# A change to a kernel

A Trainium2 kernel in raw Bass. Each change is traced through the code before it is run; then its result is given, and at the end why.

## The inputs

From the reference program:

~~~python
D_MODEL = 1024
BATCH = 1
SEQ = 512
DEPTH = 1
CONV_GROUPS = 8
ATTN_HEADS = 8
HEAD_DIM = D_MODEL // (CONV_GROUPS + ATTN_HEADS)
CONV_WIDTH = CONV_GROUPS * HEAD_DIM
ATTN_WIDTH = ATTN_HEADS * HEAD_DIM
MIX_WIDTH = CONV_WIDTH + ATTN_WIDTH
IN_WIDTH = 3 * CONV_WIDTH + 3 * ATTN_WIDTH
CONV_K = 3
MOBA_BLOCK = 256
MOBA_TOPK = 3
ATTN_Q_CHUNK = 64
PEER_HEADS = 8
PEER_NKEYS = 128
PEER_N_EXPERTS = PEER_NKEYS * PEER_NKEYS
PEER_DKEY = 256
PEER_TOPK = 16
PEER_TOKEN_CHUNK = 128
NORM_EPS = 1e-6
NEG_INF = -1e30
kernel_name = "hybrid_conv_moba_peer_block"
_drawn_inputs = setup_inputs
def setup_inputs(seed: int = 0) -> dict:
    key = jax.random.key(seed)
    ks = jax.random.split(key, 16)
    D = D_MODEL
    def nrm(k, shape, scale):
        return jax.random.normal(k, shape, jnp.float32) * scale
    return {
        "x": nrm(ks[0], (BATCH, SEQ, D), 1.0),
        "c": nrm(ks[1], (BATCH, D), 1.0),
        "ada_w": nrm(ks[2], (DEPTH, D, 6 * D), 0.5 * D ** -0.5),
        "ada_b": nrm(ks[3], (DEPTH, 6 * D), 0.02),
        "mix_pre_gain": 1.0 + nrm(ks[4], (DEPTH, D), 0.02),
        "mix_post_gain": 1.0 + nrm(ks[5], (DEPTH, D), 0.02),
        "w_in": nrm(ks[6], (DEPTH, D, IN_WIDTH), D ** -0.5),
        "conv_w": nrm(ks[7], (DEPTH, CONV_K, CONV_WIDTH), CONV_K ** -0.5),
        "group_gain": 1.0 + nrm(ks[8], (DEPTH, MIX_WIDTH), 0.02),
        "w_out": nrm(ks[9], (DEPTH, MIX_WIDTH, D), MIX_WIDTH ** -0.5),
        "ffn_pre_gain": 1.0 + nrm(ks[10], (DEPTH, D), 0.02),
        "ffn_post_gain": 1.0 + nrm(ks[11], (DEPTH, D), 0.02),
        "peer_wq": nrm(ks[12], (DEPTH, D, PEER_HEADS * PEER_DKEY), D ** -0.5),
        "peer_keys": nrm(ks[13], (DEPTH, PEER_HEADS, 2, PEER_NKEYS, PEER_DKEY // 2), (PEER_DKEY // 2) ** -0.5),
        "peer_u": nrm(ks[14], (DEPTH, PEER_N_EXPERTS, D), D ** -0.5),
        "peer_v": nrm(ks[15], (DEPTH, PEER_N_EXPERTS, D), D ** -0.5),
    }
def setup_inputs(seed=0):
    import zlib
    import numpy as np
    out = dict(_drawn_inputs(seed))
    spreads = {}
    factors = {}
    for name, (base, spread) in spreads.items():
        noise = np.random.default_rng([zlib.crc32(name.encode()), seed]).standard_normal(out[name].shape)
        drawn = base * np.exp(spread * noise) if base else spread * noise
        out[name] = __import__('jax').numpy.asarray(drawn.astype(out[name].dtype))
    for name, factor in factors.items():
        out[name] = (out[name] * factor).astype(out[name].dtype)
    return out
~~~

## The kernel

This version passes the check below. Parts that the changes do not touch are left out, as marked.

~~~python
from contextlib import ExitStack
import numpy as np
import concourse.bass as bass
from concourse import mybir
from concourse.alu_op_type import AluOpType as ALU
ACT = mybir.ActivationFunctionType
F32 = mybir.dt.float32
F16 = mybir.dt.float16
BF16 = mybir.dt.bfloat16
U32 = mybir.dt.uint32
AX = mybir.AxisListType
P = 128
D = 1024
T = 512
KC = D // P
TT = T // P
# ... lines 17 to 20 left out
NK = 128
K16 = 16
NE = NK
# ... lines 24 to 26 left out
W_SCALE = 256.0
G_SCALE = 64.0
UNSCALE = 1.0 / W_SCALE
Y_UNSCALE = 1.0 / (W_SCALE * G_SCALE)
PG1, PG1P, PGG, PG2, PG2P, PB, PCW = 0, 8, 16, 24, 32, 40, 88
NPAR = 88 + 3 * NCONV
SH1, SC1, GT1, SH2, SC2, GT2 = (8 * j for j in range(6))
# ... lines 34 to 38 left out
for _j in range(12):
    PAIRS += [("win", 2 * _j), ("ada", 16 + 2 * _j)]
for _j in range(4):
    PAIRS += [("wout", 2 * _j), ("ada", 40 + 2 * _j)]
# ... lines 43 to 48 stand in the diff
PAIR_AT = {p: n for n, p in enumerate(PAIRS)}
ADA_SEEN = {}
_n = 0
for _p, (_kind, _i) in enumerate(PAIRS):
# ... lines 53 to 55 left out
UNITS = TT * PH
# ... lines 57 to 60 left out
NV_S0 = SPLIT0["v"]
class Chain:
    def __init__(self, eng, sem):
        self.eng, self.sem, self.base, self.n = eng, sem, 0, 0
# ... lines 65 to 72 stand in the diff
    def enter(self, it, steps):
        self.start, self.base, self.n = self.n, it * steps + self.n, 0
    def leave(self, steps, times):
        assert self.n == steps, (self.n, steps)
        self.base, self.n = 0, self.start + steps * times
def build(nc, xT, c_row, par, ada, win, wout, wq, keys, u, v, out):
    a_dram = nc.dram_tensor("act_spill", (NE, P, T), F32, kind="Internal").ap()
    g_dram = nc.dram_tensor("gate_spill", (T // GBLK, P, NK, GBLK), F32, kind="Internal").ap()
    with ExitStack() as ctx:
        def sb(name, shape, dt=F32):
            return ctx.enter_context(nc.sbuf_tensor(name, shape, dt))
        def sem(name):
            return ctx.enter_context(nc.semaphore(name))
        bank = [ctx.enter_context(nc.psum_tensor(f"bank{b}", [P, 512], F32)) for b in range(8)]
        stage = sb("stage", [P, SLOTS, 2, 1024])
        w_hi = sb("w_hi", [P, RING, KC, P], F16)
        w_lo = sb("w_lo", [P, RING, KC, P], F16)
        x_sb = sb("x_sb", [P, KC, T])
# ... lines 91 to 94 left out
        par_sb = sb("par_sb", [P, NPAR])
        mod = sb("mod", [P, 48])
        amul = sb("amul", [P, 2, KC])
# ... lines 98 to 103 stand in the diff
        ident = sb("ident", [P, P])
        ident_bf = sb("ident_bf", [P, P], BF16)
        mask_bf = sb("mask_bf", [P, P], BF16)
        iota_f = sb("iota_f", [P, P], F16)
        iota16 = sb("iota16", [P, K16])
        eps_sb = sb("eps_sb", [P, 1])
        keys_sb = sb("keys_sb", [P, 2 * PH, NK])
        silu_c = keys_sb[:, 0:KC, :].rearrange("p h n -> p (h n)")
        pq = sb("pq", [P, 2, T])
        def carve(at, shape):
# ... lines 114 to 116 left out
            if len(shape) > 1:
                v_ = v_.rearrange(f"p ({names}) -> p {names}", **{f"a{j}": s for j, s in enumerate(shape)})
# ... lines 119 to 125 left out
        v_tok, at = carve(at, (TT, 512))
# ... lines 127 to 131 left out
        gate_buf, _ = carve(0, (2, NK, GBLK))
# ... lines 133 to 140 left out
        y_first = norm_tmp[:, 0, :]
        y_f, at = carve(at, (KC, T))
        assert at <= 16384
        y16 = y_sb[:, :, :].rearrange("p a b -> p (a b)").bitcast(F16).rearrange("p (a b) -> p a b", a=KC)
        y_hi, y_lo = y16[:, :, 0:T], y16[:, :, T:2 * T]
# ... lines 146 to 153 stand in the diff
        cand = sb("cand", [P, 256])
        cand2 = sb("cand2", [P, 256])
        best_v = sb("best_v", [P, K16])
        best_p = sb("best_p", [P, K16], U32)
        rank = sb("rank", [P, 2, 2, K16], U32)
        onehot16 = sb("onehot16", [P, 2, 2, 256])
        sel_i = y_sb[:, 6:8, :]
        sel_v = sb("sel_v", [P, UNITS * K16])
        sel_sum = sb("sel_sum", [P, UNITS])
        idxT = keys_sb[:, :, :].rearrange("p h n -> p (h n)").rearrange("p (a t) -> p a t", a=4)
        gateT = pq[:, 0, :]
        gate16 = pq[:, 1, 0:T // 2].bitcast(F16)
# ... lines 166 to 178 left out
        s_evac = [sem(f"tile_evacuated{j}") for j in range(2)]
        s_c = sem("c_in")
        s_silu = sem("silu_ready")
        s_ada = sem("mod_column_ready")
# ... lines 183 to 188 stand in the diff
        s_rused = sem("rstd_used")
        s_xr = sem("x_rstd_ready")
        s_act32 = sem("act32_ready")
# ... lines 192 to 206 left out
        s_ps = [sem(f"peer_scores_ready{j}") for j in range(2)]
        s_psr = [sem(f"peer_scores_read{j}") for j in range(2)]
# ... lines 209 to 228 left out
        s_ysum = sem("y_bank_summed")
        s_fin0 = sem("y_first_evacuated")
# ... lines 231 to 236 left out
        PRIMED = 1
        TWO_FREE = 2
        block = ctx.enter_context(nc.Block())
        def apart(eng):
            eng.sem_inc(s_apart, 1)
        def landed(eng, kind, i):
            p = PAIR_AT[(kind, i - i % 2)]
            eng.wait_ge(s_stage[p % SLOTS], 16 * (p // SLOTS + 1))
            return stage[:, p % SLOTS, i % 2, :]
        def landed8(eng, pair0, it, j):
            eng.wait_ge(s_stage[j // 2 % SLOTS], it * 16 + 16 * (pair0 // SLOTS + j // 8 + 1))
            return stage[:, j // 2 % SLOTS, j % 2, :]
        @block.sync
        def _(sp):
            sp.dma_start(par_sb[:, :], par).then_inc(s_par, 16)
            sp.dma_start(silu_c, c_row.to_broadcast([P, D])).then_inc(s_c, 16)
            sp.dma_start(x_sb[:, :, :], xT).then_inc(s_x, 16)
            src = {"ada": ada, "win": win, "wout": wout}
            def load_pair(slot, chunks):
                sp.dma_start(stage[:, slot, :, :], chunks.rearrange("n p f -> p n f")).then_inc(s_stage[slot], 16)
            def freed(p):
                kind, i = PAIRS[p]
                if kind == "ada":
                    sp.wait_ge(s_ada, ADA_SEEN[p])
# ... lines 261 to 287 left out
            def store_gates(blk, b):
                for r in range(2):
                    sp.wait_ge(s_gev[r], blk * 8 + 8 + PRIMED)
# ... lines 291 to 331 left out
        def _(pool):
# ... lines 333 to 340 left out
            ch.link(pool.affine_select(out=ident[:, :], in_=ident[:, :], compare_op=ALU.not_equal, fill=1.0,
                                       base=0, pattern=[[-1, P]], channel_multiplier=1))
            ch.link(pool.affine_select(out=mask_bf[:, :], in_=mask_bf[:, :], compare_op=ALU.is_ge, fill=NEG,
                                       base=0, pattern=[[-1, P]], channel_multiplier=1))
# ... lines 345 to 355 left out
            for m, y in enumerate(NORM_ORDER):
                if y < NCONV:
                    i = 12 + 3 * y + 2
                    pool.wait_ge(s_evac[i % 2], i // 2 + 1)
                else:
                    pool.wait_ge(s_ya, y - NCONV + 1)
                pool.wait_ge(s_stat, KC + m - 1)
                pool.tensor_tensor(out=sq[:, m % 2, :], in0=y_sb[:, y, :], in1=y_sb[:, y, :], op=ALU.mult
                                   ).then_inc(s_sq, 1)
# ... lines 365 to 368 left out
            pool.sem_inc(s_seli, TWO_FREE)
            key_rows = all_i[:, :, :, :].rearrange("p t h k -> p (t h) k")
            steps = 2 * 4
# ... lines 372 to 388 left out
            with pool.Fori(0, GCH // 2) as it:
                for r in range(2):
                    pool.wait_ge(s_oha[r], it + PRIMED)
                    pool.wait_ge(s_gb[r], it * 2 + PRIMED)
                    pool.tensor_copy(scal[:, r, :, :], idxT[:, :, bass.ds(it * (2 * GTOK) + GTOK * r, GTOK)]
                                     ).then_inc(s_scal, 1)
                    pool.wait_ge(s_scal, it * 2 + r + 1)
                    apart(pool)
# ... lines 397 to 400 left out
            for kc in range(1, KC, 2):
                pool.wait_ge(s_fres, kc + 1)
                pool.tensor_tensor(out=y_f[:, kc, :], in0=x_sb[:, kc, :], in1=tmp[:, 1, :], op=ALU.add
                                   ).then_inc(s_fin2[1], 1)
        @block.scalar
        def _(act):
            ch = Chain(act, s_act)
            def hi(s, piece):
                act.activation(w_hi[:, s % RING, :, :].rearrange("p a b -> p (a b)"), piece, ACT.Copy,
                               scale=W_SCALE).then_inc(s_hi, 1)
            def hi_at(s):
# ... lines 412 to 414 left out
                else:
                    piece = landed8(act, WQ_PAIR0, 0, s - SPLIT0["wq"])
                if s >= RING:
                    act.wait_ge(s_tile, s - RING + 1)
# ... lines 419 to 421 left out
                    name=nc.get_next_instruction_name(), engine=mybir.EngineType.Activation, ins=[], outs=[],
                    act_func_set_id=LOG_EXP_TABLES))
            def square(m, src, scale=1.0):
# ... lines 425 to 430 stand in the diff
                    act.wait_ge(s_rused, r - 1)
                act.activation(rstd[:, r % 2, :], src, ACT.Ln, bias=eps_sb[:, :],
                               scale=1.0 / width).then_inc(s_log, 1)
                act.wait_ge(s_log, r + 1)
                act.activation(rstd[:, r % 2, :], rstd[:, r % 2, :], ACT.Exp, scale=-0.5).then_inc(s_rstd, 1)
            for r in range(2):
                act.sem_inc(s_gev[r], PRIMED)
# ... lines 438 to 442 left out
            for kc in range(KC):
                square(kc, x_sb[:, kc, :]).then_inc(s_sq, 1)
            inverse_root(0, KC - 1, bank[6][:, :], D)
# ... lines 446 to 448 left out
            for kc in range(KC):
                act.wait_ge(s_xr, kc + 1)
                act.activation(act_hi[:, kc, :], x_rstd[:, kc, :], ACT.Identity, bias=mod[:, SH1 + kc:SH1 + kc + 1],
                               scale=amul[:, 0, kc:kc + 1]).then_inc(s_acthi, 1)
                if kc in (3, 6):
                    hi_at(2 + kc // 6)
            for i in range(12):
                act.wait_ge(s_tile, i + 1)
                src = bank[i % 2][:, :]
                if i < 4:
                    ins = act.activation(qT[:, i, :], src, ACT.Copy, scale=UNSCALE * HD ** -0.5)
                elif i < 8:
                    ins = act.activation(kT[:, i - 4, :], src, ACT.Copy, scale=UNSCALE)
# ... lines 462 to 465 left out
                ins.then_inc(s_evac[i % 2], 1)
                hi_at(i + RING)
            for k in range(STEPS):
# ... lines 469 to 479 left out
                if k < UNITS:
                    n, b = k, k % 2
                    w = P * (n % TT + 1)
# ... lines 483 to 487 left out
                if k % 3 == 2 and k < 36:
                    i = 12 + k // 3
                    if i % 3 == 0:
                        act.wait_ge(s_tile, i + 1)
                        if i >= 18:
                            act.wait_ge(s_evac[(i - 5) % 2], (i - 5) // 2 + 1)
                        act.activation(gcT[:, i // 3 % 2, :], bank[i % 2][:, :], ACT.Copy,
                                       scale=UNSCALE).then_inc(s_evac[i % 2], 1)
                    hi_at(i + RING)
                for m in range(KC):
                    if k == SUM_STEP[m]:
                        act.wait_ge(s_stat, KC + m + 1)
                        act.wait_ge(s_rused, m // 2 + 1)
                        act.activation(rstd[:, m % 2, :], bank[7][:, :], ACT.Copy).then_inc(s_gsum, 1)
                        if m % 2:
                            act.wait_ge(s_gsum, m + 1)
                            act.activation(rstd[:, :, :], rstd[:, :, :], ACT.Ln, bias=eps_sb[:, :], scale=1.0 / HD
                                           ).then_inc(s_log, 1)
                            act.wait_ge(s_log, m // 2 + 2)
                            act.activation(rstd[:, :, :], rstd[:, :, :], ACT.Exp, scale=-0.5).then_inc(s_rstd, 1)
                    if m % 2 and k == SUM_STEP[m] + 2:
                        for n in (m - 1, m):
                            act.wait_ge(s_act32, n + 1)
                            act.activation(y_hi[:, NORM_ORDER[n], :], tmp[:, n % 2, :], ACT.Copy
                                           ).then_inc(s_acthi, 1)
# ... lines 513 to 527 stand in the diff
                               bias=mod[:, SH2 + kc:SH2 + kc + 1]).then_inc(s_acthi, 1)
            with act.Fori(0, 2) as it:
                for j in range(8):
                    act.wait_ge(s_tile, it * 8 + 32 + j + 1)
                    act.wait_ge(s_ps[j % 2], it * 4 + j // 2 + PRIMED)
                    act.activation(pq[:, j % 2, :], bank[j % 2][:, :], ACT.Copy, scale=UNSCALE
                                   ).then_inc(s_evac[j % 2], 1)
                    hi(32 + j + RING, landed8(act, WQ_PAIR0, it, j + RING))
            def gelu(c, it, j, first=False):
# ... lines 537 to 539 left out
                act.activation(a_out[:, j % 4, :], bank[j % 2][:, :], ACT.Gelu_apprx_tanh,
                               scale=UNSCALE).then_inc(s_gelu, 1)
                hi(j, landed8(act, U_PAIR0, it, j + RING))
# ... lines 543 to 552 left out
            def gate_buffers(it, first):
                for b in range(2):
                    if not first:
                        act.wait_ge(s_gout[b], it * 16)
                    for j in range(8):
                        gelu(it * 16 + (G0 + 8 * b + j), it * 2 + (G0 // 8 + b), j)
                        for q in range(2):
                            act.wait_ge(s_gb[j % 2], it * 16 + 8 * b + 2 * (j // 2) + q + 1 + PRIMED)
# ... lines 561 to 577 left out
            def v_group(it, last):
                for j in range(8):
                    if not (last and j >= 6):
# ... lines 581 to 583 left out
                    if not (last and j >= 4):
                        piece = landed8(act, V_PAIR0, it, j + RING)
                        act.wait_ge(s_tile, it * 8 + SPLIT0["v"] + j + 1)
                        hi(j, piece)
            with act.Fori(0, NE // 8 - 1) as it:
                v_group(it, False)
            v_group(NE // 8 - 1, True)
# ... lines 591 to 599 stand in the diff
            def lo(s, ring, piece):
                dve.wait_ge(s_hi, s + 1)
# ... lines 602 to 607 stand in the diff
                    piece = landed(dve, kind, s - SPLIT0[kind])
                else:
                    piece = landed8(dve, WQ_PAIR0, 0, s - SPLIT0["wq"])
                lo(s, s % RING, piece)
            def ada_column(i):
                w = landed(dve, "ada", i)
# ... lines 614 to 620 stand in the diff
            for i in range(16):
                ada_column(i)
            dve.wait_ge(s_ada, 16)
            ch.link(dve.tensor_tensor(mod[:, 0:16], mod[:, 0:16], par_sb[:, PB:PB + 16], ALU.add))
            dve.scalar_tensor_tensor(out=amul[:, 0, :], in0=mod[:, SC1:SC1 + 8], scalar=1.0,
                                     in1=par_sb[:, PG1:PG1 + 8], op0=ALU.add, op1=ALU.mult).then_inc(s_mod, 1)
            dve.wait_ge(s_mod, 1)
            for kc in range(KC):
# ... lines 629 to 631 left out
                ch.link(dve.tensor_scalar(tmp[:, kc % 2, :], x_rstd[:, kc, :], amul[:, 0, kc:kc + 1],
                                          mod[:, SH1 + kc:SH1 + kc + 1], ALU.mult, ALU.add))
                dve.wait_ge(s_acthi, kc + 1)
                dve.tensor_tensor(act_lo[:, kc, :], tmp[:, kc % 2, :], act_hi[:, kc, :], ALU.subtract
                                  ).then_inc(s_actlo, 1)
# ... lines 637 to 647 stand in the diff
                                    bank[4 + (i - 9) % 2][:, :].rearrange("p (a b) -> p a b", a=TT)
                                    ).then_inc(s_vtok, 1)
            dve.wait_ge(s_vtr, 4)
            dve.tensor_copy(v_tok[:, :, 3 * P:4 * P], bank[5][:, :].rearrange("p (a b) -> p a b", a=TT)
                            ).then_inc(s_vtok, 1)
            dve.wait_ge(s_const, 1)
            for k in range(STEPS):
                if 1 <= k <= UNITS:
                    n, b = k - 1, (k - 1) % 2
                    w = P * (n % TT + 1)
# ... lines 658 to 660 left out
                    ch.link(dve.reciprocal(rrow[:, b:b + 1], psum_row[:, b:b + 1]))
                    dve.tensor_scalar(probs[:, b, 0:w], probs[:, b, 0:w], rrow[:, b:b + 1], None, ALU.mult
                                      ).then_inc(s_norm, 1)
                if k < UNITS:
                    n, b = k, k % 2
                    w = P * (n % TT + 1)
# ... lines 667 to 671 left out
                if k % 3 == 2 and k < 36:
                    i = 12 + k // 3
                    src = bank[i % 2][:, :]
                    j = (i - 12) // 3
                    if i % 3 == 1:
                        dve.wait_ge(s_tile, i + 1)
                        dve.wait_ge(s_evac[(i - 1) % 2], (i - 1) // 2 + 1)
                        dve.scalar_tensor_tensor(out=conv_in[:, j, 2:T + 2], in0=src, scalar=UNSCALE,
                                                 in1=gcT[:, (i - 1) // 3 % 2, :], op0=ALU.mult, op1=ALU.mult
                                                 ).then_inc(s_evac[i % 2], 1)
                        dve.wait_ge(s_evac[i % 2], i // 2 + 1)
                        tap = [par_sb[:, PCW + 3 * j + t:PCW + 3 * j + t + 1] for t in range(3)]
                        ch.link(dve.tensor_scalar(y_sb[:, j, :], conv_in[:, j, 0:T], tap[0], None, ALU.mult))
                        for t in (1, 2):
                            ch.link(dve.scalar_tensor_tensor(out=y_sb[:, j, :], in0=conv_in[:, j, t:T + t],
                                                             scalar=tap[t], in1=y_sb[:, j, :],
                                                             op0=ALU.mult, op1=ALU.add))
                    if i % 3 == 2:
                        dve.wait_ge(s_tile, i + 1)
                        dve.scalar_tensor_tensor(out=y_sb[:, j, :], in0=src, scalar=UNSCALE, in1=y_sb[:, j, :],
                                                 op0=ALU.mult, op1=ALU.mult).then_inc(s_evac[i % 2], 1)
                    lo_at(i + RING)
                for m in range(1, KC, 2):
                    if k == SUM_STEP[m] + 1:
                        dve.wait_ge(s_rstd, m // 2 + 2)
                        for n in (m - 1, m):
# ... lines 698 to 700 left out
                            dve.scalar_tensor_tensor(out=tmp[:, n % 2, :], in0=y_sb[:, y, :],
                                                     scalar=par_sb[:, PGG + y:PGG + y + 1], in1=rstd[:, n % 2, :],
                                                     op0=ALU.mult, op1=ALU.mult).then_inc(s_act32, 1)
                    if k == SUM_STEP[m] + 3:
                        for n in (m - 1, m):
                            y = NORM_ORDER[n]
                            dve.wait_ge(s_acthi, KC + n + 1)
                            dve.tensor_tensor(y_lo[:, y, :], tmp[:, n % 2, :], y_hi[:, y, :], ALU.subtract
                                              ).then_inc(s_actlo, 1)
# ... lines 710 to 729 stand in the diff
                if kc >= 2:
                    dve.wait_ge(s_x1[kc % 2], kc // 2)
                dve.scalar_tensor_tensor(out=tmp[:, kc % 2, :], in0=mix_out[:, kc, :],
                                         scalar=gmul[:, 0, kc:kc + 1], in1=rstd[:, 1, :],
                                         op0=ALU.mult, op1=ALU.mult).then_inc(s_res, 1)
                if kc % 2 == 0:
                    dve.wait_ge(s_res, kc + 1)
                    dve.tensor_tensor(x_sb[:, kc, :], x_sb[:, kc, :], tmp[:, 0, :], ALU.add).then_inc(s_x1[0], 1)
            dve.wait_ge(s_res, KC)
            dve.sem_inc(s_rused, 1)
# ... lines 740 to 742 left out
            for kc in range(KC + 1):
                if kc < KC:
                    if kc >= 2:
                        dve.wait_ge(s_actlo, 2 * KC + kc - 1)
                    dve.scalar_tensor_tensor(out=tmp[:, kc % 2, :], in0=x_sb[:, kc, :], scalar=amul[:, 1, kc:kc + 1],
                                             in1=rstd[:, 0, :], op0=ALU.mult, op1=ALU.mult).then_inc(s_act32, 1)
                if kc:
                    dve.wait_ge(s_acthi, 2 * KC + kc)
                    dve.scalar_tensor_tensor(out=act_lo[:, kc - 1, :], in0=tmp[:, (kc - 1) % 2, :],
                                             scalar=mod[:, SH2 + kc - 1:SH2 + kc], in1=act_hi[:, kc - 1, :],
# ... lines 753 to 795 stand in the diff
                lo(it * 8 + SPLIT0["u"] + j + RING, j % RING, landed8(dve, U_PAIR0, it, j + RING))
            def unit(it, j):
                r = j % 2
                ch.link(dve.tensor_tensor(
# ... lines 800 to 807 stand in the diff
                dve.wait_ge(s_seli, it * 8 + j - 1 + TWO_FREE)
                dve.tensor_tensor(onehot16[:, r, :, :].rearrange("p h (k a) -> p (h k) a", a=K16),
                                  rank[:, r, :, :].rearrange("p h k -> p (h k)").unsqueeze(2)
# ... lines 811 to 817 stand in the diff
                    unit(it, j)
                u_lo(it, 7)
            ch.leave(steps, UNITS // 8)
            sv = sel_v[:, :].rearrange("p (u k) -> p u k", k=K16)
            ch.link(dve.tensor_copy(sel_sum[:, :].unsqueeze(2), sv[:, :, 0:1]))
            dve.tensor_tensor(sv, sv, sel_sum[:, :].unsqueeze(2).to_broadcast([P, UNITS, K16]), ALU.subtract
                              ).then_inc(s_selv, 1)
            g = UNITS // 8
            for j in range(8):
                if j == 2:
                    dve.wait_ge(s_selexp, 1)
                    ch.link(dve.tensor_reduce(sel_sum[:, :], sv, AX.X, ALU.add))
                    ch.link(dve.reciprocal(sel_sum[:, :], sel_sum[:, :]))
                    dve.scalar_tensor_tensor(out=sv, in0=sv, scalar=G_SCALE,
                                             in1=sel_sum[:, :].unsqueeze(2).to_broadcast([P, UNITS, K16]),
                                             op0=ALU.mult, op1=ALU.mult).then_inc(s_gate, 1)
                if j < 7:
                    u_lo(g, j)
                if j == 5:
# ... lines 837 to 839 left out
                    ch.link(dve.tensor_copy(gateT[:, :], bank[4][:, :]))
                    ch.link(dve.tensor_copy(gate16[:, :], gateT[:, :]))
                    dve.tensor_copy(idxT[:, 2, :], gate16[:, :])
                    dve.tensor_tensor(idxT[:, 3, :], gateT[:, :], gate16[:, :], ALU.subtract).then_inc(s_idx, 1)
            with dve.Fori(0, GCH // 8) as it:
                for j in range(8):
                    r = j % 2
                    dve.wait_ge(s_scal, it * 8 + j + 1)
                    dve.wait_ge(s_gb[r], it * 8 + 2 * (j // 2) + PRIMED)
                    for t in range(GTOK):
                        for q, rows_ in ((2, oh_h), (3, oh_l)):
                            ins = dve.tensor_scalar(rows_[:, r, t, :], iota_f[:, :], scal[:, r, 0, t:t + 1],
                                                    scal[:, r, q, t:t + 1], ALU.is_equal, ALU.mult)
                    ins.then_inc(s_oha[r], 1)
                    lo(it * 8 + SPLIT0["u"] + G0 + j - 1 + RING, (j - 1) % RING,
                       landed8(dve, U_PAIR0 + G0 // 2, it, j - 1 + RING))
            u_lo((G0 + GCH) // 8 - 1, 7)
            with dve.Fori((G0 + GCH) // 8, NE // 8 - 1) as it:
                for j in range(8):
                    u_lo(it, j)
            def weigh(c, it, j):
# ... lines 861 to 863 left out
                dve.tensor_tensor(wgt[:, j % 2, :], a_in[:, j % 4, :], g_in[:, j % 4, :], ALU.mult
# ... lines 865 to 868 left out
            def v_group(it, last):
                for j in range(8):
                    if not (last and j >= 6):
                        weigh(it * 8 + j + 2, it, j + 2)
                    if not (last and j >= 4):
                        lo(it * 8 + SPLIT0["v"] + j + RING, j % RING, landed8(dve, V_PAIR0, it, j + RING))
            for j in range(8):
                u_lo(NE // 8 - 1, j)
                if j in (4, 5):
                    weigh(j - 4, 0, j - 4)
            with dve.Fori(0, NE // 8 - 1) as it:
                v_group(it, False)
# ... lines 881 to 886 stand in the diff
                    dve.wait_ge(s_fin2[kc % 2], kc // 2)
                if kc == 0:
                    ch.link(dve.tensor_scalar(gmul[:, 0, 0:1], gmul[:, 1, 0:1], 1.0 / Y_UNSCALE, None, ALU.mult))
                dve.scalar_tensor_tensor(out=tmp[:, kc % 2, :], in0=y_first if kc == 0 else bank[kc][:, :],
                                         scalar=gmul[:, 0, 0:1] if kc == 0 else gmul[:, 1, kc:kc + 1],
                                         in1=rstd[:, 1, :], op0=ALU.mult, op1=ALU.mult).then_inc(s_fres, 1)
                if kc % 2 == 0:
                    dve.wait_ge(s_fres, kc + 1)
                    dve.tensor_tensor(y_f[:, kc, :], x_sb[:, kc, :], tmp[:, 0, :], ALU.add).then_inc(s_fin2[0], 1)
        @block.tensor
        def _(pe):
            def stat(m, kc, n, lhs, dst):
# ... lines 899 to 904 stand in the diff
                if p == 2:
                    pe.wait_ge(s_lo, s + 1)
                w = w_lo if p == 2 else w_hi
                a = rhs[p == 1]
                for n, kc in enumerate(order):
                    ins = pe.matmul(dst[:, :], w[:, ring, kc, :], a[:, kc, :], start=(p == 0 and n == 0),
# ... lines 911 to 913 left out
            def tile(s, ring, dst, **more):
                for p in range(3):
                    part(s, ring, p, dst, **more)
            def tile_at(s, **more):
                pe.wait_ge(s_evac[s % 2], s // 2)
                tile(s, s % RING, bank[s % 2], **more)
            def first_two(s, ready, rhs=(act_hi, act_lo), order=range(KC), early=0):
                dst = [bank[s % 2], bank[(s + 1) % 2]]
                for i in range(2):
                    if s:
                        pe.wait_ge(s_evac[(s + i) % 2], (s + i) // 2)
                    pe.wait_ge(s_hi, s + i + 1)
                def low(which):
                    for i in range(2):
                        pe.wait_ge(s_lo, s + i + 1)
                        for kc in which:
                            ins = pe.matmul(dst[i][:, :], w_lo[:, (s + i) % RING, kc, :], rhs[0][:, kc, :],
# ... lines 931 to 933 left out
                for n, kc in enumerate(order):
                    for p, there in enumerate((s_acthi, s_actlo)):
                        pe.wait_ge(there, ready + n + 1)
                        for i in range(2):
                            pe.matmul(dst[i][:, :], w_hi[:, (s + i) % RING, kc, :], rhs[p][:, kc, :],
# ... lines 939 to 942 left out
            for r in range(2):
                pe.sem_inc(s_ps[r], PRIMED)
                pe.sem_inc(s_gb[r], PRIMED)
# ... lines 946 to 948 left out
            def v_transpose(j):
                pe.wait_ge(s_evac[j % 2], 4 + j // 2 + 1)
# ... lines 951 to 961 left out
            def scores(n):
# ... lines 963 to 966 left out
                dst = bank[2 + b]
# ... lines 968 to 990 left out
            for k in range(STEPS):
                i = 12 + k // 3
                if k < 36:
                    if k % 3 == 0:
                        pe.wait_ge(s_evac[i % 2], i // 2)
                    part(i, i % RING, k % 3, bank[i % 2])
# ... lines 997 to 1006 left out
                for m in range(KC):
                    if k == SUM_STEP[m]:
                        if m:
                            pe.wait_ge(s_gsum, m)
                        stat(KC + m, 0, 1, group_ones, bank[7])
# ... lines 1012 to 1028 stand in the diff
            def peer_tile(it, j):
                pe.wait_ge(s_evac[j % 2], it * 4 + 16 + j // 2)
                tile(it * 8 + 32 + j, j % RING, bank[j % 2])
                if j:
# ... lines 1033 to 1042 left out
            for b in range(2):
                pe.wait_ge(s_evac[b], 24)
            def expert_tile(it, j):
# ... lines 1046 to 1049 left out
                tile(it * 8 + SPLIT0["u"] + j, j % RING, bank[j % 2])
# ... lines 1051 to 1053 left out
            for j in range(8):
                expert_tile(UNITS // 8, j)
                if j == 4:
                    pe.wait_ge(s_gate, 1)
                    pe.wait_ge(s_seli, UNITS + TWO_FREE)
                    for q, src in enumerate((sel_i[:, 0, :], sel_i[:, 1, :], sel_v[:, :])):
                        for tt in range(TT):
                            ins = pe.transpose(bank[2 + q][:, P * tt:P * tt + P], src[:, P * tt:P * tt + P],
                                               ident[:, :])
                    ins.then_inc(s_gtr, 1)
            def spread(it, j):
                r = j % 2
                pe.wait_ge(s_ohb, it * 8 + j + 1)
                pe.wait_ge(s_oha[r], it * 4 + j // 2 + 1 + PRIMED)
                pe.wait_ge(s_gev[r], it * 8 + 2 * (j // 2) + PRIMED)
                for q in range(2):
                    dst = bank[2 + 2 * r + q]
# ... lines 1071 to 1085 left out
            for r in range(2):
                pe.wait_ge(s_gev[r], GCH + PRIMED)
# ... lines 1088 to 1092 left out
            def v_bank(j, dt, first=False, last=False):
                for w, a in ((w_hi, wgt_hi), (w_hi, wgt_lo), (w_lo, wgt_hi)):
                    ins = pe.matmul(bank[dt][:, :], w[:, j % RING, dt, :], a[:, j % 4, :],
                                    start=(first and a is wgt_hi and w is w_hi), stop=(last and w is w_lo))
                return ins
            def v_tile(it, j):
                v_ready(it, j)
                for dt in range(KC):
                    ins = v_bank(j, dt)
                ins.then_inc(s_tile, 1)
            v_ready(0, 0)
            for dt in (2, 3, 4, 5, 6, 7, 0, 1):
                if dt == 0:
                    pe.wait_ge(s_gelu, NE)
                ins = v_bank(0, dt, first=True)
# ... lines 1108 to 1110 left out
            with pe.Fori(1, NE // 8 - 1) as it:
                for j in range(8):
                    v_tile(it, j)
            for j in range(6):
# ... lines 1115 to 1128 stand in the diff
def columns(vec):
    return vec.reshape(-1, P).T
def kernel(**inputs):
# ... lines 1132 to 1135 left out
    arrays = {
# ... lines 1137 to 1142 left out
        "ada": np.ascontiguousarray(i["ada_w"][0].T).reshape(48, P, D),
# ... lines 1144 to 1146 left out
        "keys": np.ascontiguousarray(i["peer_keys"][0].reshape(2 * PH, NK, P).transpose(2, 0, 1)),
        "u": np.ascontiguousarray(i["peer_u"][0].reshape(NE, P, KC, P).transpose(0, 3, 2, 1)).reshape(NE, P, D),
        "v": np.ascontiguousarray(i["peer_v"][0].reshape(NE, P, D)),
# ... lines 1150 to 1157 left out
    return np.ascontiguousarray(o.transpose(1, 0, 2).reshape(D, T).T).reshape(1, T, D)
~~~

## The check

Each version is built for the chip and then run in the instruction-level simulator with its race detector on. The run must end, and the outputs must be finite and agree with the reference within bounds. A version can fail by a data race, a semaphore race, a deadlock, NaN or inf, wrong values, a read of memory that it has not written, or a refusal by the build. The simulator fills memory that was never written with NaN and refuses most reads of bytes that still belong to an earlier tile.

## Change 1, to the kernel above

~~~diff
--- before.py
+++ after.py
@@ -43,6 +43,8 @@
 WQ_PAIR0 = len(PAIRS)
 U_PAIR0 = WQ_PAIR0 + 8
 V_PAIR0 = U_PAIR0 + NE // 2
+STAT_MIX = 2 * KC
+STAT2 = 2 * KC + 1
 SLOTS = 4
 RING = 4
 SPLIT0 = {"win": 0, "wout": 24, "wq": 32, "u": 48, "v": 48 + NE}
@@ -65,8 +67,9 @@
     def mark(self, ins):
         self.n += 1
         ins.then_inc(self.sem, 1)
-    def settle(self):
-        self.eng.wait_ge(self.sem, self.base + self.n)
+        return self.n
+    def settle(self, n=None):
+        self.eng.wait_ge(self.sem, self.base + (self.n if n is None else n))
     def link(self, ins):
         self.mark(ins)
         self.settle()
@@ -98,6 +101,7 @@
         gmul = sb("gmul", [P, 2, KC])
         norm_tmp = sb("norm_tmp", [P, 6, T])
         rstd, sq, tmp = (norm_tmp[:, 2 * j:2 * j + 2, :] for j in range(3))
+        sq_sum = tmp[:, 0, :]
         a_out = norm_tmp[:, 2:6, :]
         ones = sb("ones", [P, P])
         group_ones = sb("group_ones", [P, P])
@@ -146,8 +150,8 @@
         negmax = sb("negmax", [P, 2])
         psum_row = sb("psum_row", [P, 2])
         rrow = sb("rrow", [P, 2])
-        top_v = sb("top_v", [P, TT, K16])
-        top_i = sb("top_i", [P, TT, K16], U32)
+        top_v = sb("top_v", [P, 2, TT, K16])
+        top_i = sb("top_i", [P, 2, TT, K16], U32)
         work1 = sb("work1", [P, TT, NK])
         all_v = sb("all_v", [P, TT, 2 * PH, K16])
         all_i = sb("all_i", [P, TT, 2 * PH, K16])
@@ -183,6 +187,8 @@
         s_mod = sem("mod_ready")
         s_sq = sem("squares_ready")
         s_stat = sem("squares_summed")
+        s_sqd = sem("square_to_add_ready")
+        s_sqadd = sem("squares_added")
         s_gsum = sem("group_sum_copied")
         s_log = sem("log_ready")
         s_rstd = sem("rstd_ready")
@@ -425,6 +431,12 @@
                 if m >= 2:
                     act.wait_ge(s_stat, m - 1)
                 return act.activation(sq[:, m % 2, :], src, ACT.Square, scale=scale)
+            def square_to_add(norm, i, src, scale=1.0):
+                if i >= 2:
+                    act.wait_ge(s_sqadd, (KC - 1) * norm + max(1, i - 2))
+                elif norm == 0:
+                    act.wait_ge(s_stat, 2 * KC)
+                return act.activation(sq[:, i % 2, :], src, ACT.Square, scale=scale)
             def inverse_root(r, m, src, width):
                 act.wait_ge(s_stat, m + 1)
                 if r:
@@ -513,15 +525,15 @@
             for i in range(KC):
                 act.wait_ge(s_tile, 24 + i + 1)
                 act.activation(mix_out[:, i, :], bank[i % 2][:, :], ACT.Copy, scale=UNSCALE)
-                square(2 * KC + i, bank[i % 2][:, :], UNSCALE).then_inc(s_evac[i % 2], 1)
+                square_to_add(0, i, bank[i % 2][:, :], UNSCALE).then_inc(s_evac[i % 2], 1)
                 act.wait_ge(s_evac[i % 2], (24 + i) // 2 + 1)
-                act.sem_inc(s_sq, 1)
+                act.sem_inc(s_sqd, 1)
                 hi_at(24 + i + RING)
-            inverse_root(5, 3 * KC - 1, bank[5][:, :], D)
+            inverse_root(5, STAT_MIX, bank[5][:, :], D)
             for kc in range(KC):
                 act.wait_ge(s_x1[kc % 2], kc // 2 + 1)
-                square(3 * KC + kc, x_sb[:, kc, :]).then_inc(s_sq, 1)
-            inverse_root(6, 4 * KC - 1, bank[6][:, :], D)
+                square(STAT2 + kc, x_sb[:, kc, :]).then_inc(s_sq, 1)
+            inverse_root(6, STAT2 + KC - 1, bank[6][:, :], D)
             for kc in range(KC):
                 act.wait_ge(s_act32, KC + kc + 1)
                 act.activation(act_hi[:, kc, :], tmp[:, kc % 2, :], ACT.Identity,
@@ -591,9 +603,9 @@
             act.wait_ge(s_fin0, 1)
             for kc in range(KC):
                 act.wait_ge(s_ysum, kc + 1)
-                square(4 * KC + kc, y_first[:, :] if kc == 0 else bank[kc][:, :],
-                       1.0 if kc == 0 else Y_UNSCALE).then_inc(s_sq, 1)
-            inverse_root(7, 5 * KC - 1, bank[0][:, :], D)
+                square_to_add(1, kc, y_first[:, :] if kc == 0 else bank[kc][:, :],
+                              1.0 if kc == 0 else Y_UNSCALE).then_inc(s_sqd, 1)
+            inverse_root(7, STAT2 + KC, bank[0][:, :], D)
         @block.vector
         def _(dve):
             ch = Chain(dve, s_dve)
@@ -602,6 +614,14 @@
                 dve.scalar_tensor_tensor(out=w_lo[:, ring, :, :].rearrange("p a b -> p (a b)"), in0=piece,
                                          scalar=W_SCALE, in1=w_hi[:, ring, :, :].rearrange("p a b -> p (a b)"),
                                          op0=ALU.mult, op1=ALU.subtract).then_inc(s_lo, 1)
+            def add_square(norm, i):
+                if i == 0:
+                    return
+                dve.wait_ge(s_sqd, KC * norm + i + 1)
+                if i > 1:
+                    dve.wait_ge(s_sqadd, (KC - 1) * norm + i - 1)
+                dve.tensor_tensor(sq_sum, sq[:, 0, :] if i == 1 else sq_sum, sq[:, i % 2, :], ALU.add
+                                  ).then_inc(s_sqadd, 1)
             def lo_at(s):
                 if s < SPLIT0["wq"]:
                     kind = "win" if s < SPLIT0["wout"] else "wout"
@@ -614,7 +634,7 @@
                 dve.tensor_tensor_reduce(out=w, in0=w, in1=silu_c, scale=1.0, scalar=0.0, op0=ALU.mult,
                                          op1=ALU.add, accum_out=mod[:, i:i + 1]).then_inc(s_ada, 1)
             for r in range(2):
-                dve.sem_inc(s_psr[r], PRIMED)
+                dve.sem_inc(s_psr[r], TWO_FREE)
                 dve.sem_inc(s_oha[r], PRIMED)
             dve.wait_ge(s_par, 16)
             dve.wait_ge(s_silu, 1)
@@ -637,11 +657,13 @@
             dve.sem_inc(s_rused, 1)
             for s in range(RING):
                 lo_at(s)
+            ada_column(16)
+            ada_column(17)
             for i in range(12):
                 lo_at(i + RING)
                 if i % 2:
-                    ada_column(16 + i - 1)
-                    ada_column(16 + i)
+                    ada_column(16 + i + 1)
+                    ada_column(16 + i + 2)
                 if i >= 9:
                     dve.wait_ge(s_vtr, i - 8)
                     dve.tensor_copy(v_tok[:, :, P * (i - 9):P * (i - 8)],
@@ -710,20 +732,22 @@
                         dve.sem_inc(s_rused, 1)
                 if k % 6 == 5 and k < 36:
                     i = 12 + k // 3
-                    ada_column(16 + i - 1)
-                    ada_column(16 + i)
+                    ada_column(16 + i + 1)
+                    ada_column(16 + i + 2)
             for i in range(KC):
+                add_square(0, i)
                 lo_at(24 + i + RING)
-                if i % 2:
-                    ada_column(40 + i - 1)
-                    ada_column(40 + i)
-            dve.wait_ge(s_ada, 48)
-            ch.link(dve.tensor_tensor(mod[:, 16:48], mod[:, 16:48], par_sb[:, PB + 16:PB + 48], ALU.add))
-            dve.tensor_tensor(gmul[:, 0, :], mod[:, GT1:GT1 + 8], par_sb[:, PG1P:PG1P + 8], ALU.mult)
-            ch.link(dve.tensor_tensor(gmul[:, 1, :], mod[:, GT2:GT2 + 8], par_sb[:, PG2P:PG2P + 8], ALU.mult))
-            dve.tensor_scalar(gmul[:, 1, :], gmul[:, 1, :], Y_UNSCALE, None, ALU.mult)
-            ch.link(dve.scalar_tensor_tensor(out=amul[:, 1, :], in0=mod[:, SC2:SC2 + 8], scalar=1.0,
-                                             in1=par_sb[:, PG2:PG2 + 8], op0=ALU.add, op1=ALU.mult))
+                if i % 2 and i < 7:
+                    ada_column(40 + i + 1)
+                    ada_column(40 + i + 2)
+                if i == 5:
+                    dve.wait_ge(s_ada, 48)
+                    ch.link(dve.tensor_tensor(mod[:, 16:48], mod[:, 16:48], par_sb[:, PB + 16:PB + 48], ALU.add))
+                    dve.tensor_tensor(gmul[:, 0, :], mod[:, GT1:GT1 + 8], par_sb[:, PG1P:PG1P + 8], ALU.mult)
+                    ch.link(dve.tensor_tensor(gmul[:, 1, :], mod[:, GT2:GT2 + 8], par_sb[:, PG2P:PG2P + 8], ALU.mult))
+                    dve.tensor_scalar(gmul[:, 1, :], gmul[:, 1, :], Y_UNSCALE, None, ALU.mult)
+                    ch.link(dve.scalar_tensor_tensor(out=amul[:, 1, :], in0=mod[:, SC2:SC2 + 8], scalar=1.0,
+                                                     in1=par_sb[:, PG2:PG2 + 8], op0=ALU.add, op1=ALU.mult))
             dve.wait_ge(s_rstd, 6)
             dve.wait_ge(s_actlo, 2 * KC)
             for kc in range(KC):
@@ -753,43 +777,50 @@
                                              op0=ALU.add, op1=ALU.subtract).then_inc(s_actlo, 1)
             dve.wait_ge(s_act32, 2 * KC)
             dve.sem_inc(s_rused, 1)
-            def top16(n, vals, idx, srcs, works, meanwhile=None):
-                apart(dve)
-                for q in range(n):
-                    ins = dve.max(vals[q][:, 0:8], srcs[q])
-                ch.mark(ins)
-                if meanwhile is not None:
-                    meanwhile()
-                ch.settle()
-                apart(dve)
-                for q in range(n):
-                    dve.max_index(idx[q][:, 0:8], vals[q][:, 0:8], srcs[q])
-                for q in range(n):
-                    ins = dve.match_replace(out=works[q], in_to_replace=vals[q][:, 0:8], in_values=srcs[q],
-                                            imm_value=-3.0e38)
-                ch.link(ins)
-                apart(dve)
-                for q in range(n):
-                    ins = dve.max(vals[q][:, 8:16], works[q])
-                ch.link(ins)
-                apart(dve)
-                for q in range(n):
-                    ins = dve.max_index(idx[q][:, 8:16], vals[q][:, 8:16], works[q])
-                ch.link(ins)
-            steps = 8 * 5
+            def top16(groups, vals, idx, srcs, works, after_max=None, before_last=None):
+                def step(put, seen=None):
+                    marks = []
+                    for g, qs in enumerate(groups):
+                        if seen is not None:
+                            ch.settle(seen[g])
+                        apart(dve)
+                        for q in qs:
+                            ins = put(q)
+                        marks.append(ch.mark(ins))
+                    return marks
+                seen = step(lambda q: dve.max(vals[q][:, 0:8], srcs[q]))
+                if after_max is not None:
+                    after_max()
+                seen = step(lambda q: dve.max_index(idx[q][:, 0:8], vals[q][:, 0:8], srcs[q]), seen)
+                seen = step(lambda q: dve.match_replace(out=works[q], in_to_replace=vals[q][:, 0:8],
+                                                        in_values=srcs[q], imm_value=-3.0e38))
+                seen = step(lambda q: dve.max(vals[q][:, 8:16], works[q]), seen)
+                if before_last is not None:
+                    before_last()
+                step(lambda q: dve.max_index(idx[q][:, 8:16], vals[q][:, 8:16], works[q]), seen)
+            steps = 8 * (5 * 2 + 1)
             with dve.Fori(0, 2) as it:
                 ch.enter(it, steps)
-                for j in range(8):
-                    lo(it * 8 + 32 + j + RING, j % RING, landed8(dve, WQ_PAIR0, it, j + RING))
-                    dve.wait_ge(s_ps[j % 2], it * 4 + j // 2 + 1 + PRIMED)
-                    src = bank[2 + j % 2]
-                    top16(TT, [top_v[:, q, :] for q in range(TT)], [top_i[:, q, :] for q in range(TT)],
-                          [src[:, NK * q:NK * q + NK] for q in range(TT)], [work1[:, q, :] for q in range(TT)])
-                    dve.sem_inc(s_psr[j % 2], 1)
+                def keep(j):
+                    ch.settle()
                     dve.tensor_copy(all_v[:, :, bass.ds(it * 8 + j, 1), :].rearrange("p t h k -> p t (h k)"),
-                                    top_v[:, :, :])
-                    ch.link(dve.tensor_copy(
-                        all_i[:, :, bass.ds(it * 8 + j, 1), :].rearrange("p t h k -> p t (h k)"), top_i[:, :, :]))
+                                    top_v[:, j % 2, :, :])
+                    ch.mark(dve.tensor_copy(
+                        all_i[:, :, bass.ds(it * 8 + j, 1), :].rearrange("p t h k -> p t (h k)"),
+                        top_i[:, j % 2, :, :]))
+                for j in range(8):
+                    r = j % 2
+                    dve.wait_ge(s_ps[r], it * 4 + j // 2 + 1 + PRIMED)
+                    src = bank[2 + j % 4]
+                    top16(((0, 1), (2, 3)), [top_v[:, r, q, :] for q in range(TT)],
+                          [top_i[:, r, q, :] for q in range(TT)],
+                          [src[:, NK * q:NK * q + NK] for q in range(TT)], [work1[:, q, :] for q in range(TT)],
+                          after_max=(lambda: keep(j - 1)) if j else None,
+                          before_last=lambda: lo(it * 8 + 32 + j + RING, j % RING,
+                                                 landed8(dve, WQ_PAIR0, it, j + RING)))
+                    dve.sem_inc(s_psr[r], 1)
+                keep(7)
+                ch.settle()
             ch.leave(steps, 2)
             rows = all_v[:, :, :, :].rearrange("p t h k -> p (t h) k")
             def u_lo(it, j):
@@ -800,8 +831,9 @@
                     cand[:, :].rearrange("p (a b) -> p a b", a=K16),
                     rows[:, bass.ds(it * 16 + 2 * j, 1), :].rearrange("p a k -> p k a").to_broadcast([P, K16, K16]),
                     rows[:, bass.ds(it * 16 + 2 * j + 1, 1), :].to_broadcast([P, K16, K16]), ALU.add))
-                top16(1, [best_v], [best_p], [cand[:, :]], [cand2[:, :]],
-                      meanwhile=(lambda: u_lo(it, j - 1)) if j else None)
+                top16(((0,),), [best_v], [best_p], [cand[:, :]], [cand2[:, :]],
+                      before_last=(lambda: u_lo(it, j - 1)) if j else None)
+                ch.settle()
                 dve.tensor_copy(sel_v[:, bass.ds(it * 128 + K16 * j, K16)], best_v[:, :])
                 dve.tensor_scalar(rank[:, r, 0, :], best_p[:, :], 4, None, ALU.logical_shift_right)
                 ch.link(dve.tensor_scalar(rank[:, r, 1, :], best_p[:, :], 15, None, ALU.bitwise_and))
@@ -811,7 +843,7 @@
                                   .to_broadcast([P, 2 * K16, K16]),
                                   iota16[:, :].unsqueeze(1).to_broadcast([P, 2 * K16, K16]),
                                   ALU.is_equal).then_inc(s_rank, 1)
-            steps = 8 * 6
+            steps = 8 * 7
             with dve.Fori(0, UNITS // 8) as it:
                 ch.enter(it, steps)
                 for j in range(8):
@@ -881,6 +913,8 @@
             v_group(NE // 8 - 1, True)
             dve.wait_ge(s_ysum, 1)
             dve.tensor_scalar(y_first, bank[0][:, :], Y_UNSCALE, None, ALU.mult).then_inc(s_fin0, 1)
+            for kc in range(KC):
+                add_square(1, kc)
             dve.wait_ge(s_rstd, 8)
             for kc in range(KC):
                 if kc >= 2:
@@ -899,6 +933,9 @@
                 pe.wait_ge(s_sq, m + 1)
                 pe.matmul(dst[:, :], lhs[:, :], sq[:, m % 2, :], start=(kc == 0), stop=(kc == n - 1)
                           ).then_inc(s_stat, 1)
+            def stat_sum(norm, dst):
+                pe.wait_ge(s_sqadd, (KC - 1) * (norm + 1))
+                pe.matmul(dst[:, :], ones[:, :], sq_sum, start=True, stop=True).then_inc(s_stat, 1)
             def part(s, ring, p, dst, rhs=(act_hi, act_lo), order=range(KC)):
                 if p == 0:
                     pe.wait_ge(s_hi, s + 1)
@@ -1012,17 +1049,15 @@
             first_two(24, KC, rhs=(y_hi, y_lo), order=NORM_ORDER, early=KC - 2)
             for i in range(2, KC):
                 tile_at(24 + i, rhs=(y_hi, y_lo), order=NORM_ORDER)
-                for n in ((0, 1) if i == 2 else (i - 1,)):
-                    stat(2 * KC + n, n, KC, ones, bank[5])
-            stat(3 * KC - 1, KC - 1, KC, ones, bank[5])
-            for kc in range(KC):
-                stat(3 * KC + kc, kc, KC, ones, bank[6])
+            stat_sum(0, bank[5])
+            for kc in range(KC):
+                stat(STAT2 + kc, kc, KC, ones, bank[6])
             pe.wait_ge(s_keys, 16)
             def peer_scores(it, j):
                 pe.wait_ge(s_evac[j % 2], it * 4 + 16 + j // 2 + 1)
-                pe.wait_ge(s_psr[j % 2], it * 4 + j // 2 + PRIMED)
+                pe.wait_ge(s_psr[j % 2], it * 4 + j // 2 - 1 + TWO_FREE)
                 for tt in range(TT):
-                    ins = pe.matmul(bank[2 + j % 2][:, NK * tt:NK * tt + NK], pq[:, j % 2, P * tt:P * tt + P],
+                    ins = pe.matmul(bank[2 + j % 4][:, NK * tt:NK * tt + NK], pq[:, j % 2, P * tt:P * tt + P],
                                     keys_sb[:, bass.ds(it * 8 + j, 1), :].rearrange("p a n -> p (a n)"),
                                     start=True, stop=True)
                 ins.then_inc(s_ps[j % 2], 1)
@@ -1115,14 +1150,11 @@
                 v_tile(NE // 8 - 1, j)
             v_ready(NE // 8 - 1, 6)
             v_ready(NE // 8 - 1, 7)
-            for dt in range(KC + 2):
-                if dt < KC:
-                    v_bank(6, dt)
-                    v_bank(7, dt, last=True).then_inc(s_ysum, 1)
-                if dt == 2:
-                    pe.wait_ge(s_fin0, 1)
-                if dt >= 2:
-                    stat(4 * KC + dt - 2, dt - 2, KC, ones, bank[0])
+            for dt in range(KC):
+                v_bank(6, dt)
+                v_bank(7, dt, last=True).then_inc(s_ysum, 1)
+            pe.wait_ge(s_fin0, 1)
+            stat_sum(1, bank[0])
 def tiles(w):
     k, n = w.shape
     return np.ascontiguousarray(w.reshape(k // P, P, n // P, P).transpose(2, 1, 0, 3)).reshape(n // P, P, k)
~~~

### Trace

1. Hunks, in order.
- Constants `STAT_MIX = 16` and `STAT2 = 17`.
- `Chain.mark` returns a count, and `settle` takes one.
- `sq_sum = tmp[:, 0, :]`, which is norm_tmp row 4.
- `top_v` and `top_i` gain a factor of 2.
- New semaphores `s_sqd` and `s_sqadd`.
- ACT `square_to_add`.
- The ACT mix loop signals `s_sqd`; x1 squares and roots 5 and 6 are renumbered.
- The ACT final norm uses `s_sqd`; root 7 is renumbered.
- DVE `add_square` over sq, tmp and `s_sqadd`.
- `s_psr` is primed by 2.
- Ada columns move one pair earlier (two hunks), and the modulation block moves into `i == 5`.
- `top16` is regrouped, the peer loop uses banks 2 to 5 and `keep`, and steps become 88.
- `unit` has 7 marks.
- DVE adds the final squares.
- PE gets `stat_sum`, one statistic for the mix norm, a renumbered x1 loop, peer scores in four banks, and a shorter last V loop.

2. Space. `top_v` and `top_i` each grow by 4*16*4 = 256 bytes per partition. That growth is small, so no sum is taken.

3. Could squares overwrite data not yet added? Square i waits `s_sqadd >= 7*norm + max(1, i - 2)`. For i=2 it waits 1: add 1 has read sq 0 and 1. For i=3 it waits 1, and add 1 again covers slot 1. For i=7 it waits 5: add 5 read square 5. The counts match the slots. At i=0, norm 0, `act.wait_ge(s_stat, 2 * KC)` shows PE has finished its last read of sq.

4. Is `sq_sum` free at the mix norm? Its last readers are ACT's y_hi copy and DVE's y_lo subtraction of an even n. DVE waited `s_acthi >= KC + n + 1` for the first. For the second, add 1 waits `s_sqd >= 2`, which follows `s_tile >= 26`, and out-projection tiles need every y_lo through `s_actlo`. Each later add waits on the previous one through `s_sqadd`, so the same-engine read-after-write has a semaphore, as the Trainium skill's VectorE page requires. PE reads after `s_sqadd >= 7`. DVE next writes tmp after `s_rstd >= 6`, which follows that matmul. All operands here are SBUF fp32, and both inputs start at partition 0.

5. Do the ada columns still meet their loads? Stage pairs run win 0, ada 16, win 2, ada 18, win 4. DVE takes win 0 and 2 in `lo_at(0..3)`, then columns 16 and 17. At i=1 it takes win 4 and then ada 18. Win 4 sits in win 0's slot, already free on the DVE side. A middle trip, k=5, has i=13 and takes columns 30 and 31. At k=35, i=23, it takes 40 and 41 after `lo_at(27)`, which uses pair wout 2. The mix loop takes 42 to 47 at i=1, 3 and 5, so `s_ada` reaches 48 just before the wait at i=5. The ADA_SEEN lines are left out, but column order is unchanged, so its counts keep their meaning.

6. Statistic count on `s_stat`. The first two norms give 16. `stat_sum(0)` makes 17, and `inverse_root(5, STAT_MIX, ...)` waits 17. The x1 loop should add 8, giving 25, and root 6 waits `STAT2 + 7 + 1 = 25`. `stat_sum(1)` makes 26, and root 7 waits `17 + 8 + 1 = 26`. This side is consistent.

7. Square count on `s_sq`, which `stat` also indexes by m: `pe.wait_ge(s_sq, m + 1)`. Who increments it now? ACT makes 8 for the x norm. Pool makes 8 in the NORM_ORDER loop, total 16. The mix loop now does `act.sem_inc(s_sqd, 1)`, giving `s_sq` nothing. The x1 loop does `square(STAT2 + kc, ...).then_inc(s_sq, 1)`, 8 more. The final norm goes to `s_sqd`. The total is 24.

8. PE's x1 loop by hand. At kc=0, m=17, so the wait is `s_sq >= 18`, while square 0 brings only 17; PE needs square 1. Square 1 has m=18 and waits `s_stat >= 17`, given by `stat_sum(0)`, so it runs. At kc=3 PE waits 21, which is square 4; ACT's square 4 has m=21 and waits `s_stat >= 20`, met by x1 statistics 0 to 2. The loop advances one square late. At kc=7, m=24, the wait is `s_sq >= 25`. Only 24 increments exist.

9. Could an omitted line supply one more? Before the change, mix square i raised `s_sq` to 17+i and `stat(16+i)` waited 17+i; the last wait was 40 for 16+8+8+8 increments. A hidden extra would have let every PE read pass one square early there, a race in a version that passes. Unchanged lines therefore give exactly 16, and the printed changed lines add only 8. `stat_sum` and `add_square` touch only `s_sqadd`, `s_sqd` and `s_stat`.

10. What follows: PE stops before the eighth x1 matmul, `s_stat` stays at 24, and ACT waits for 25 in `inverse_root(6, ...)`. DVE then lacks rstd 7 for the second modulation. No engine can raise `s_sq`, since ACT's only remaining squares signal `s_sqd`.

11. Does the one-late loop race before that? Statistic kc reads slot kc%2 after square kc+1, in the other slot. Square kc+2 waits `s_stat >= 18 + kc`, which is statistic kc itself. No overwrite precedes its reader.

12. Remaining places. Peer marks: five steps of two groups plus `keep` give 11, times 8 is 88; `unit` gives 1+5+1 = 7. `s_psr` primed 2 with wait `it*4 + j//2 + 1` requires the score tile four back to be read, matching four banks. `keep(j-1)` settles before reading the other top slot. The reader of `best_p` has `ch.settle()`. Those lie past the stop anyway.

13. Weighing: spaces, operands and early orders close. The certain fault on every schedule is the wait for 25 on a semaphore that ends at 24, because one index m now serves two counts that differ by one. The forecast is that the run stops with PE, ACT and DVE waiting, before the peer phase.

Verdict before the run: it deadlocks (chance of passing: 3 in 100).

### Result

The version deadlocked.

~~~text
DeadlockException: Deadlock detected!
simulate(): machine quiescent with 21 timeline(s) still parked — deadlock:
  core 0 I-145: parked on SemWait { wait: SyncWait { sync_type: semaphore, id: 109, ant_name: Some("lo_ready"), wait_mode: sem_ge_imm, wait_value: Some(38), wait_reg: None }, receive_overhead_ns: 0 }
  core 0 I-1586: parked on SemWait { wait: SyncWait { sync_type: semaphore, id: 118, ant_name: Some("squares_summed"), wait_mode: sem_ge_imm, wait_value: Some(25), wait_reg: None }, receive_overhead_ns: 4 }
  core 0 I-3165: parked on SemWait { wait: SyncWait { sync_type: semaphore, id: 123, ant_name: Some("rstd_ready"), wait_mode: sem_ge_imm, wait_value: Some(7), wait_reg: None }, receive_overhead_ns: 7 }
[cut]
~~~

## Trying a fix

Steps 7, 8 and 10 found this fault: `s_sq` ends at 24, while `stat` with m = 24 asks for 25. The message's `squares_summed` wait for 25 is ACT's root 6, and its `rstd_ready` wait for 7 is DVE's; the printed part of the cut message omits PE's wait.

~~~diff
--- before.py
+++ after.py
@@ -931,5 +931,5 @@
         def _(pe):
             def stat(m, kc, n, lhs, dst):
-                pe.wait_ge(s_sq, m + 1)
+                pe.wait_ge(s_sq, m + 1 if m < STAT2 else m)
                 pe.matmul(dst[:, :], lhs[:, :], sq[:, m % 2, :], start=(kc == 0), stop=(kc == n - 1)
                           ).then_inc(s_stat, 1)
~~~

Statistics 0 to 15 keep their waits; the x1 statistics, m = 17 to 24, now wait for 17 to 24 squares, exactly the square each reads, in the slot `m % 2` that ACT wrote. `s_stat` then reaches 25 and root 6 runs. The remaining risk lies in what the stop hid: the four-bank peer scores, the `s_psr` priming and any left-out wait on it, and the final additions. Their printed counts close, so a pass is likely. Chance of passing: 83 in 100.

The patched version passed the check.

The run confirms that the wait one too high was the fault and that no other stopped this version; it was not run on a chip. The hunks for the peer phase and the ada columns ran only together, so none is proven alone. The patch cures the fault and gives up nothing of the change. One extra `act.sem_inc(s_sq, 1)` before ACT's x1 squares would mend the counts too.

## Why change 1 failed

The deciding rule is the code's arithmetic: a wait above the sum of every increment never ends. Before the change each mix statistic raised `s_stat` once and each mix square raised `s_sq` once, so one index `m` could serve both counts. A chip would hang too; the Trainium skill's page on debugging hangs lists unsatisfiable semaphore waits as a cause.

The trace in hindsight. The forecast was right. Steps 7 and 8 decided it, and step 10 gave the waits of ACT and DVE.

One step is false in a detail. Step 11 says "Statistic kc reads slot kc%2"; the code reads `sq[:, m % 2, :]` with m = 17 + kc, so the slot is (kc + 1) % 2. The order it claims still holds, since the squares use the same m.

Step 9 reasons about left-out lines from the old final wait of 40; the result agrees with it. Steps 5 and 7 take the unprinted start of `PAIRS` and the length of `NORM_ORDER` as given. The pass of the patched version raises no objection to the peer phase of step 12.

To carry over. When a change replaces several signalled steps by one, recount every semaphore that shares an index with the changed one, and compare the last wait of each later user with the total of its increments.
